# A change to a kernel

A Trainium2 kernel in Tile. Each change is traced through the code before it is run; then its result is given, and at the end why.

## The inputs

From the reference program:

~~~python
D_MODEL = 1024
BATCH = 1
SEQ = 256
DEPTH = 1
ROPE_THETA = 10000.0
NORM_EPS = 1e-6
GN_EPS = 1e-5
RET_HEADS = 4
RET_DK = 64
RET_DV = 128
RET_CHUNK = 128
NSA_HEADS = 8
NSA_KV_HEADS = 2
NSA_DK = 64
NSA_GROUP = NSA_HEADS // NSA_KV_HEADS
CMP_BLOCK = 32
CMP_STRIDE = 16
CMP_HID = 256
SLC_BLOCK = 64
SLC_TOPK = 16
SLC_LOCAL = 2
WINDOW = 512
NSA_QBLOCK = 128
SEL_BIG = 1e9
NEG = -1e30
D_RET = RET_HEADS * RET_DV
D_NSA = NSA_HEADS * NSA_DK
D_MIX = D_RET + D_NSA
RET_QK = RET_HEADS * RET_DK
NSA_KV = NSA_KV_HEADS * NSA_DK
NSA_GATES = 3 * NSA_HEADS
SPLITS = [RET_QK, RET_QK, D_RET, D_RET, D_NSA] + [NSA_KV] * 6 + [NSA_GATES]
IN_COLS = sum(SPLITS)
D_FF = 2816
CONV_WIDTH = 3
HGRN_HEADS = 8
HGRN_DK = 128
HGRN_DV = D_MODEL // HGRN_HEADS
HGRN_KEY_WIDTH = HGRN_HEADS * HGRN_DK
HGRN_WIDTH = HGRN_HEADS * HGRN_DV
HGRN_CHUNK = 64
HYENA_WIDTH = D_MODEL
HYENA_SHORT = 3
HYENA_BANDS = 16
HYENA_EMB = 1 + 2 * HYENA_BANDS
HYENA_FILTER_HIDDEN = 64
PEER_HEADS = 8
def setup_inputs(seed=0):
    out = dict(first_inputs(seed))
    for name, value in second_inputs(seed + 1).items():
        if name != "x":
            out[name + "_2"] = value
    return out
def setup_inputs(seed=0):
    import zlib
    import numpy as np
    out = dict(_drawn_inputs(seed))
    spreads = {}
    factors = {'ret_gn_w': 3.49,
     'cmp_k_pos': 46.385,
     'cmp_v_pos': 5.25,
     'norm_mix_post': 3.033,
     'norm_ffn_pre': 3.095,
     'norm_ffn_post': 4.147,
     'norm_mix_g_2': 7.52,
     'hgrn_lb_logits_2': 8.0,
     'hgrn_norm_g_2': 41.799,
     'hyena_conv_b_2': 31.188,
     'filt_w1_2': 3.268,
     'filt_b1_2': 8.0,
     'filt_freq1_2': 8.0,
     'filt_w2_2': 3.158,
     'filt_b2_2': 8.0,
     'filt_freq2_2': 8.0,
     'filt_w3_2': 2.987,
     'filt_decay_2': 8.0,
     'norm_ffn_g_2': 50.008,
     'norm_final_g_2': 22.667}
    for name, (base, spread) in spreads.items():
        noise = np.random.default_rng([zlib.crc32(name.encode()), seed]).standard_normal(out[name].shape)
        drawn = base * np.exp(spread * noise) if base else spread * noise
        out[name] = __import__('jax').numpy.asarray(drawn.astype(out[name].dtype))
    for name, factor in factors.items():
        out[name] = (out[name] * factor).astype(out[name].dtype)
    return out
~~~

## The kernel

This version passes the check below. Parts that the changes do not touch are left out, as marked.

~~~python
import math
from contextlib import ExitStack
import numpy as np
import concourse.bass as bass
import concourse.tile as tile
from concourse import mybir
from concourse._compat import with_exitstack
import concourse._compat as _compat
def _warn_once_fixed(msg, *args, **kwargs):
    kwargs.pop("level", None)
    pass
_compat.warn_once_per_call_stack = _warn_once_fixed
_compat.log.warn_once_per_call_stack = _warn_once_fixed
try:
    import concourse.bass as _b
    _b.log.warn_once_per_call_stack = _warn_once_fixed
except Exception:
    pass
F32 = mybir.dt.float32
F32R = mybir.dt.float32r
BF = mybir.dt.bfloat16
I32 = mybir.dt.int32
U32 = mybir.dt.uint32
AF = mybir.ActivationFunctionType
OP = mybir.AluOpType
AX = mybir.AxisListType
PS = bass.MemoryType.PSUM
T = 256
D = 1024
NEG = -1e30
def _consts():
# ... lines 32 to 40 left out
    def rope(pos):
        ang = (pos.astype(f)[None, :] * inv[(p % 32)][:, None]).astype(f)
        return np.cos(ang).astype(f), (np.sin(ang) * sign[:, None]).astype(f)
# ... lines 44 to 50 left out
    dec = np.where(diff[:, None, :] >= 0,
                   np.exp(lg[None, :, None].astype(np.float64) * np.maximum(diff, 0)[:, None, :]), 0.0)
    c["decay"] = (dec * 0.125).astype(f).reshape(128, 1024)
    t = np.arange(T).reshape(2, 128).T
    valid = (np.arange(16)[None, None, :] * 16 + 31 <= t[:, :, None]) & (np.arange(16) < 15)
# ... lines 56 to 105 left out
    def pack_a(w, cols):
        wc = w[:, np.concatenate(cols)].reshape(8, 128, len(cols), 128)
        return np.ascontiguousarray(wc.transpose(2, 1, 0, 3)).reshape(len(cols), 128, 1024)
    def pack_b(w):
        k, n = w.shape
        wc = w.reshape(k // 256, 2, 128, n // 512, 512)
        return np.ascontiguousarray(wc.transpose(3, 0, 2, 1, 4)).reshape(n // 512, k // 256, 128, 1024)
# ... lines 113 to 172 left out
def tile_block(ctx: ExitStack, tc: tile.TileContext, a, out):
    nc = tc.nc
    E = ctx.enter_context
    cons = E(tc.tile_pool(name="cons", bufs=1))
    wp = E(tc.tile_pool(name="wp", bufs=1))
    hpool = E(tc.tile_pool(name="hT", bufs=1))
    xst = ExitStack()
    act = xst.enter_context(tc.tile_pool(name="act", bufs=1))
    psum = E(tc.tile_pool(name="psum", bufs=1, space=PS))
    NRAW, NHI = 4, 3
    def pmm(shape, dt=F32):
        return psum.tile(shape, dt, name="mm", bufs=4)
    def pax(shape, dt=F32):
        return psum.tile(shape, dt, name="ax", bufs=4)
    ident = cons.tile([128, 128], F32, name="ident")
    mhalf = cons.tile([128, 8], F32, name="mhalf")
    nc.vector.memset(mhalf, -0.5)
    def f32(ap):
        return ap.bitcast(F32)
    sides = []
    def pump(n):
        while n > 0 and sides:
            try:
                next(sides[0])
                n -= 1
            except StopIteration:
                sides.pop(0)
    def beside(gen):
        sides.append(gen)
        return gen
    def finish(gen):
        while gen in sides:
            pump(1)
    def flush():
        pump(1 << 30)
    def zipped(*gens):
        gens = list(gens)
        while gens:
            for g in list(gens):
                try:
                    yield next(g)
                except StopIteration:
                    gens.remove(g)
    cnt = [0]
    def chunk(src, n=1024, pool_lo=0.0, gate=None):
        r = wp.tile([128, n], F32, name="wraw", bufs=NRAW)
        nc.sync.dma_start(r, src)
        hi = wp.tile([128, n], F32R, name="whi", bufs=NHI)
        if gate is not None:
            nc.vector.tensor_copy(hi[:, 0:1], gate[0][:, 0:1])
        nc.scalar.activation(hi, r, AF.Copy)
        lo = wp.tile([128, n], F32R, name="wlo", bufs=3)
        if gate is not None:
            nc.vector.tensor_copy(lo[:, 0:1], gate[1][:, 0:1])
        cnt[0] += 1
        eng = nc.gpsimd if (cnt[0] * pool_lo) % 1.0 + pool_lo >= 1.0 else nc.vector
        eng.tensor_tensor(lo, r, f32(hi), OP.subtract)
        return hi, lo
    def split(hi, lo, src):
        nc.scalar.activation(hi, src, AF.Copy)
        nc.vector.tensor_tensor(lo, src, f32(hi), OP.subtract)
    def lin_a(ps, w, xs, pool=None):
        (wh, wl), (xh, xl) = w, xs
        for k in range(8):
            s = slice(k * 128, k * 128 + 128)
            nc.tensor.matmul(ps, wh[:, s], xh[:, k, :], start=(k == 0), stop=False)
            nc.tensor.matmul(ps, wh[:, s], xl[:, k, :], start=False, stop=False)
        for k in range(8):
            s = slice(k * 128, k * 128 + 128)
            nc.tensor.matmul(ps, wl[:, s], xh[:, k, :], start=False, stop=(k == 7))
    def lin_b(ps2, w, xs, k0, nk, first, last, n=512, tiles=(0, 1)):
        (wh, wl), (xh, xl) = w, xs
        for i in tiles:
            ti = slice(i * 128, i * 128 + 128)
            for q, (wt, xt) in enumerate(((wh, xh), (wh, xl), (wl, xh))):
                for k in range(nk):
                    nc.tensor.matmul(ps2[i], xt[:, k0 + k, ti], wt[:, k * n:(k + 1) * n],
                                     start=(first and q == 0 and k == 0),
                                     stop=(last and q == 2 and k == nk - 1))
    def bcast_row(name):
        src = a[name]
        t = act.tile([128, D], F32, name="nw", bufs=2)
        nc.sync.dma_start(t, bass.AP(tensor=src.tensor, offset=src.offset, ap=[[0, 128], [1, D]]))
        return t
    def rstd_of(ss, n, scale, eps):
        nc.vector.tensor_scalar(ss, ss, scale, eps, op0=OP.mult, op1=OP.add)
        r = cons.tile([128, n], F32, name="rstd", bufs=4)
        nc.gpsimd.tensor_tensor(r, ss, mhalf[:, :n], OP.pow)
        return r
    junk = act.tile([128, D], BF, name="junk")
    def rstd_sum(ss):
        nc.vector.tensor_tensor(ss[:, 0:1], ss[:, 0:1], ss[:, 1:2], OP.add)
        return rstd_of(ss[:, 0:1], 1, 1.0 / D, 1e-6)
    def square_sum(ss, h, src):
        nc.scalar.activation(junk[:, :512], src, AF.Square, accum_out=ss[:, h:h + 1])
    def half(h):
        return slice(h * 512, h * 512 + 512)
    class Norm:
        def __init__(self, x, nw):
            self.x, self.nw = x, nw
            self.hi = hpool.tile([128, 8, T], F32R, name="hThi", bufs=1)
            self.lo = hpool.tile([128, 8, T], F32R, name="hTlo", bufs=1)
            self.ss, self.xw, self.dg = {}, {}, {}
        def square(self, i, h):
            if i not in self.ss:
                self.ss[i] = cons.tile([128, 2], F32, name="ss", bufs=4)
            square_sum(self.ss[i], h, self.x[:, i, half(h)])
        def weigh(self, i):
            self.xw[i] = act.tile([128, D], F32, name="xn", bufs=2)
            for h in range(2):
                nc.vector.tensor_tensor(self.xw[i][:, half(h)], self.x[:, i, half(h)], self.nw[:, half(h)], OP.mult)
        def ready(self, i):
            r = rstd_sum(self.ss[i])
            self.dg[i] = act.tile([128, 128], F32, name="diag", bufs=2)
            nc.vector.tensor_scalar(self.dg[i], ident, r, None, op0=OP.mult)
        def turn(self, i):
            ti = slice(i * 128, i * 128 + 128)
            for h in range(2):
                p = pax([128, 4, 128])
                for k in range(4):
                    kk = h * 4 + k
                    nc.tensor.matmul(p[:, k, :], self.xw[i][:, kk * 128:kk * 128 + 128], self.dg[i],
                                     start=True, stop=True)
                split(self.hi[:, h * 4:h * 4 + 4, ti], self.lo[:, h * 4:h * 4 + 4, ti], p)
    class Post:
        def __init__(self, x, nw, norm):
            self.x, self.nw, self.norm = x, nw, norm
            self.ss, self.y = {}, {}
        def piece(self, i, h, ps):
            if i not in self.ss:
                self.ss[i] = cons.tile([128, 2], F32, name="ssp", bufs=2)
                self.y[i] = act.tile([128, D], F32, name="xn", bufs=2)
            square_sum(self.ss[i], h, ps)
            nc.vector.tensor_tensor(self.y[i][:, half(h)], ps, self.nw[:, half(h)], OP.mult)
        def finish(self, i):
            r = rstd_sum(self.ss[i])
            for h in range(2):
                xh = self.x[:, i, half(h)]
                nc.vector.scalar_tensor_tensor(xh, self.y[i][:, half(h)], r, xh, op0=OP.mult, op1=OP.add)
                self.norm.square(i, h)
            self.norm.weigh(i)
            self.norm.ready(i)
    drm = E(tc.tile_pool(name="dram", bufs=1, space=bass.MemoryType.DRAM))
    kfd = drm.tile([8, 128, 512], F32, name="kfd")
    abs_, dftws = [], []
    def filters(fp):
        dftw = fp.tile([128, 2, 2, 128], F32, name="dftw")
        nc.sync.dma_start(dftw, a["dft"][:, 0:512].rearrange("p (c i f) -> p c i f", c=2, i=2))
        dftws.append(dftw)
        tcol = fp.tile([128, 4], F32, name="ftcol")
        nc.sync.dma_start(tcol, a["tcol"])
        fvec = fp.tile([64, 4], F32, name="fvec")
        nc.sync.dma_start(fvec, a["fvec"])
        fw1 = fp.tile([33, 64], F32, name="fw1")
        nc.sync.dma_start(fw1, a["fw1"])
        fw2 = fp.tile([64, 64], F32, name="fw2")
        nc.sync.dma_start(fw2, a["fw2"])
        zT = fp.tile([33, T], F32, name="zT")
        nc.sync.dma_start(zT, a["zT"])
        hid = zT
        for l, wt in enumerate((fw1, fw2)):
            p = pax([128, T])
            nc.tensor.matmul(p[:64], wt, hid, start=True, stop=True)
            y = fp.tile([64, T], F32, name="siny")
            nc.vector.tensor_scalar(y, p[:64], fvec[:, 2 * l:2 * l + 1], fvec[:, 2 * l + 1:2 * l + 2],
                                    op0=OP.add, op1=OP.mult)
            n = fp.tile([64, T], F32, name="sinn", bufs=1)
# ... lines 340 to 347 left out
            hid = fp.tile([64, T], F32, name=f"fhid{l}")
# ... lines 349 to 351 left out
        for j in range(8):
            w3 = fp.tile([64, 2, 128], F32, name="fw3", bufs=2)
            nc.sync.dma_start(w3, a["fw3"][j].rearrange("p (d c) -> p d c", d=2))
            dec = fp.tile([128, 2, 128], F32, name="fdec", bufs=2)
# ... lines 356 to 360 left out
            win = fp.tile([128, 2, 2, 128], F32, name="fwin", bufs=1)
# ... lines 362 to 367 left out
            ab = fp.tile([128, 2, 2, 128], F32, name="fab", bufs=4)
            nc.gpsimd.tensor_tensor(ab[:, 0], win[:, :, 1], win[:, :, 0], OP.add)
            nc.gpsimd.tensor_tensor(ab[:, 1], win[:, :, 1], win[:, :, 0], OP.subtract)
            abs_.append(ab)
            yield
    def spectra(fp):
        for j in range(8):
# ... lines 375 to 379 left out
            od = fp.tile([128, 2, 2, 128], F32, name="fod", bufs=2)
            nc.scalar.activation(od, pk, AF.Copy)
            kf = fp.tile([128, 2, 2, 128], F32, name="fkf", bufs=1)
            nc.gpsimd.tensor_tensor(kf[:, 0], od[:, 0], od[:, 1], OP.add)
            nc.gpsimd.tensor_tensor(kf[:, 1], od[:, 0], od[:, 1], OP.subtract)
            nc.sync.dma_start(kfd[j], kf.rearrange("p a b c -> p (a b c)"))
            yield
    warm = act.tile([128, 512], BF, name="nw", bufs=2)
    nc.gpsimd.memset(warm, 0.0)
    wps = pax([128, 512])
    for _ in range(16):
        nc.tensor.matmul(wps, warm[:, :128], warm, start=True, stop=True)
    x = act.tile([128, 2, D], F32, name="x", bufs=1)
# ... lines 393 to 410 left out
    fpool = fst.enter_context(tc.tile_pool(name="filt", bufs=1))
    filt, specs = filters(fpool), spectra(fpool)
    def way_out(src, nk, xT, post, ahead, aside):
        for hf in range(2):
            pp = [pmm([128, 512]) for _ in range(2)]
            n = nk - hf * NHI
            for c in range(n):
                w = ahead.pop(0) if ahead else chunk(src[hf, c])
                lin_b(pp, w, xT, c * 2, 2, c == 0, c == nk - 1)
                aside(hf, c)
            if hf == 0:
                for i in range(2):
                    post.piece(i, 0, pp[i])
        flush()
        ws = [(c, chunk(src[1, c])) for c in range(n, nk)]
        for i in range(2):
# ... lines 427 to 430 left out
    def turned(nrm):
        next(specs)
        nrm.turn(0)
        for _ in range(3):
            next(specs)
        nrm.turn(1)
        return nrm.hi, nrm.lo
    b1 = ExitStack()
    pool = b1.enter_context(tc.tile_pool(name="b1", bufs=1))
    rope = pool.tile([128, 672], F32, name="rope")
    perm, cosT, sinT = rope[:, 0:128], rope[:, 128:384], rope[:, 384:640]
    ccos, csin = rope[:, 640:656], rope[:, 656:672]
    decay = pool.tile([128, 4, T], F32, name="decay")
    nsac = pool.tile([128, 232], F32, name="nsac")
# ... lines 445 to 447 left out
    cmask = pool.tile([128, 128], BF, name="cmask")
    identb = pool.tile([128, 128], BF, name="identb")
    gnw = pool.tile([128, 4], F32, name="gnw")
    qk = pool.tile([128, 10, T], F32, name="qk")
    silT = pool.tile([128, 4, T], F32, name="silT")
    vb = pool.tile([128, 2, 768], F32, name="vb")
    gate = pool.tile([128, 2, 24], F32, name="gate")
    mixT = (pool.tile([128, 8, T], F32R, name="mixhi"), pool.tile([128, 8, T], F32R, name="mixlo"))
    kc = pool.tile([128, 2, 128], F32, name="kc")
    nc.gpsimd.memset(kc, 0.0)
    vch = pool.tile([128, 8, 64], F32, name="vch")
    flat = {}
    for s in "kv":
        pos = pool.tile([128, 2, 16], F32, name=f"pos{s}")
        fl = pool.tile([128, 16, 2, 16], F32, name=f"flat{s}")
        nc.gpsimd.memset(fl, 0.0)
        flat[s] = (fl, pos)
    def tables():
        nc.sync.dma_start(rope, a["rope"])
        yield
        nc.sync.dma_start(decay, a["decay"].rearrange("p (h t) -> p h t", h=4))
        nc.sync.dma_start(nsac, a["nsa"])
        nc.sync.dma_start(gnw, a["gnw"])
        for s in "kv":
            nc.sync.dma_start(flat[s][1], a[f"c{s}pos"].rearrange("p (b j) -> p b j", b=2))
        nc.vector.tensor_copy(identb, ident)
        nc.vector.tensor_copy(cmask, nsac[:, 0:128])
        yield
    def rope_to(dst, src_ps, n, cos, sin):
        q = pool.tile([128, T], F32, name="qraw", bufs=2)
        nc.scalar.activation(q[:, :n], src_ps, AF.Copy)
        late.append((rope_rest, (dst, q, n, cos, sin)))
    def catch_up():
        while late:
            f, args = late.pop(0)
            f(*args)
    late = []
    def rope_rest(dst, q, n, cos, sin):
        p2 = pax([128, T])
        nc.tensor.matmul(p2[:, :n], perm, q[:, :n], start=True, stop=True)
        t1 = pool.tile([128, T], F32, name="rt1", bufs=2)
        nc.gpsimd.tensor_tensor(t1[:, :n], q[:, :n], cos, OP.mult)
        t2 = pool.tile([128, T], F32, name="rt2", bufs=2)
        nc.vector.tensor_tensor(t2[:, :n], p2[:, :n], sin, OP.mult)
        nc.vector.tensor_tensor(dst, t1[:, :n], t2[:, :n], OP.add)
    def proj_v():
        pv = [[pmm([128, 512]) for _ in range(2)] for _ in range(2)]
        for k in range(8):
            wh, wl = pre[k] if k < 2 else chunk(a["wb1"][k], 792)
            for i in range(2):
                ti = slice(i * 128, i * 128 + 128)
# ... lines 499 to 502 left out
            if k > 2:
                pump(1)
        for i in range(2):
            nc.scalar.activation(gate[:, i, :], pv[i][1][:, 256:280], AF.Sigmoid)
            nc.vector.tensor_copy(vb[:, i, 0:512], pv[i][0])
            nc.vector.tensor_copy(vb[:, i, 512:768], pv[i][1][:, 0:256])
    def proj(j, bank=pmm):
        w = chunk(a["wa1"][j])
        ps = bank([128, T])
        lin_a(ps, w, hT)
        catch_up()
        if j < 10:
            rope_to(qk[:, j, :], ps, T, cosT, sinT)
        elif j < 12:
            fl, pos = flat["kv"[j - 10]]
            v = ps.rearrange("p (n a b) -> p a n b", a=8, b=2)
            for g in range(2):
                gs_ = slice(g * 64, g * 64 + 64)
                for par in range(2):
                    for half in range(2):
                        hs = slice(half * 8, half * 8 + 8)
                        nc.vector.tensor_tensor(
                            fl[par * 64:par * 64 + 64, hs, g, 0:15], v[gs_, :, half:half + 15, par],
                            pos[gs_, par, hs].unsqueeze(2).to_broadcast([64, 8, 15]), OP.add)
        else:
            h = j - 12
            nc.scalar.activation(decay[:, h, :], ps, AF.Copy)
            nc.vector.tensor_scalar(silT[:, h, :], ps, gnw[:, h:h + 1], None, op0=OP.mult)
    def compress():
        hidT, w2 = {}, {}
        for s in "kv":
            fl, pos = flat[s]
            ph = pax([128, 256])
            for c in range(4):
                w1 = wp.tile([128, 4, 256], F32, name="wraw", bufs=NRAW)
# ... lines 538 to 542 left out
            part = pool.tile([128, 256], F32, name="hidp")
# ... lines 544 to 546 left out
            for c in range(2):
                nc.tensor.matmul(pt[:, c, :], part[:, c * 128:c * 128 + 128], stack, start=True, stop=True)
            hidT[s] = pool.tile([128, 2, 2, 16], F32, name=f"hidT{s}")
            nc.scalar.activation(hidT[s].rearrange("p c g n -> p c (g n)"), pt, AF.Gelu_apprx_tanh)
            w2[s] = pool.tile([128, 2, 64], F32, name=f"w2{s}")
            nc.sync.dma_start(w2[s], a[f"c{s}w2"].rearrange("p (c d) -> p c d", c=2))
            yield
        pk = pax([128, 32])
        for dup in range(2):
            for c in range(2):
                nc.tensor.matmul(pk[dup * 64:dup * 64 + 64], w2["k"][:, c, :],
                                 hidT["k"][:, c].rearrange("p g n -> p (g n)"), start=(c == 0), stop=(c == 1))
        ct = pool.tile([128, 2, 16], F32, name="ct")
        st = pool.tile([128, 2, 16], F32, name="st")
        nc.gpsimd.tensor_copy(ct, ccos.unsqueeze(1).to_broadcast([128, 2, 16]))
        nc.gpsimd.tensor_copy(st, csin.unsqueeze(1).to_broadcast([128, 2, 16]))
        fl2 = lambda t: t.rearrange("p g n -> p (g n)")
        rope_to(kc[:, :, 0:16], pk.rearrange("p (g n) -> p g n", g=2), 32, ct, st)
        yield
        catch_up()
        pvc = pax([128, 64])
        hv4 = pool.tile([128, 2, 2, 4, 16], F32, name="hv4")
        for c in range(2):
            nc.vector.tensor_copy(hv4[:, c], hidT["v"][:, c].unsqueeze(2).to_broadcast([128, 2, 4, 16]))
            nc.tensor.matmul(pvc, hv4[:, c].rearrange("p g r n -> p (g r n)"), w2["v"][:, c, :],
                             start=(c == 0), stop=(c == 1))
        nc.vector.tensor_tensor(vch, pvc.unsqueeze(1).to_broadcast([128, 8, 64]),
                                hmask.unsqueeze(2).to_broadcast([128, 8, 64]), OP.mult)
        yield
    ret = []
    ROWS = (slice(0, 64), slice(64, 128))
    def retain():
        s0 = pool.tile([128, 4, T], F32, name="rs0")
        s1 = pool.tile([128, 4, 128], F32, name="t2k", bufs=2)
        for dst, t0, n in ((s0, 0, T), (s1, 128, 128)):
            p = [pax([128, 2, n]) for _ in range(2)]
            for pr in range(2):
                for hh, q in enumerate(ROWS):
                    nc.tensor.matmul(p[hh][:, pr, :], qk[q, 2 + pr, t0:t0 + 128], qk[q, pr, t0:t0 + n],
                                     start=True, stop=True)
            for hh in range(2):
                nc.vector.tensor_tensor(dst[:, hh::2, :], p[hh], decay[:, hh::2, 0:n], OP.mult)
            yield
        for i in range(2):
            po = pax([128, 4, 128])
            for h in range(4):
                nc.tensor.matmul(po[:, h, :], s0[:, h, i * 128:i * 128 + 128], vb[:, 0, h * 128:h * 128 + 128],
                                 start=True, stop=(i == 0))
                if i:
                    nc.tensor.matmul(po[:, h, :], s1[:, h, :], vb[:, 1, h * 128:h * 128 + 128],
                                     start=False, stop=True)
            mu = pool.tile([128, 4], F32, name="mu", bufs=2)
            nc.vector.tensor_reduce(mu, po, AX.X, OP.add)
            nc.vector.tensor_scalar(mu, mu, 1.0 / 128, None, op0=OP.mult)
            cen = pool.tile([128, 4, 128], F32, name="cen", bufs=2)
            nc.vector.tensor_tensor(cen, po, mu.unsqueeze(2).to_broadcast([128, 4, 128]), OP.subtract)
            sq = pool.tile([128, 4, 128], F32, name="t2k", bufs=2)
            nc.scalar.activation(sq, cen, AF.Square)
            va = pool.tile([128, 4], F32, name="va", bufs=2)
            nc.vector.tensor_reduce(va, sq, AX.X, OP.add)
            r = rstd_of(va, 4, 1.0 / 128, 1e-5)
            nc.vector.tensor_tensor(cen, cen, r.unsqueeze(2).to_broadcast([128, 4, 128]), OP.mult)
            ret.append(cen)
            yield
    def retain_out():
        for _ in range(4):
            yield
        for i in range(2):
            pt = pax([128, 4, 128])
            for h in range(4):
                nc.tensor.transpose(pt[:, h, :], ret[i][:, h, :], ident)
            ti = slice(i * 128, i * 128 + 128)
            y = pool.tile([128, 4, 128], F32, name="t2k", bufs=2)
            nc.vector.tensor_tensor(y, pt, silT[:, :, ti], OP.mult)
            split(mixT[0][:, 0:4, ti], mixT[1][:, 0:4, ti], y)
            yield
    ecs, pcTs, pOs, sms, PTs = {}, {}, {}, {}, {}
    def attend_cmp(i, bank=pax):
        ti = slice(i * 128, i * 128 + 128)
        ec = pool.tile([128, 8, 16], F32, name="ec", bufs=2)
        pc = [bank([128, 4, 128]) for _ in range(2)]
        for b in range(4):
            for g, q in enumerate(ROWS):
                nc.tensor.matmul(pc[g][:, b, :], qk[q, 4 + b, ti], kc[q, g, :], start=True, stop=True)
        for g in range(2):
            nc.vector.tensor_tensor(ec[:, g * 4:g * 4 + 4], pc[g][:, :, 0:16],
                                    nvalid[:, i].unsqueeze(1).to_broadcast([128, 4, 16]), OP.add)
        yield
        cm = pool.tile([128, 8], F32, name="cm", bufs=2)
        nc.vector.tensor_reduce(cm, ec, AX.X, OP.max)
        nc.vector.tensor_tensor(ec, ec, cm.unsqueeze(2).to_broadcast([128, 8, 16]), OP.subtract)
        nc.scalar.activation(ec, ec, AF.Exp, scale=0.125)
        nc.vector.tensor_tensor(ec, ec, valid[:, i].unsqueeze(1).to_broadcast([128, 8, 16]), OP.mult)
        nc.vector.tensor_reduce(cm, ec, AX.X, OP.add)
        nc.vector.tensor_scalar(cm, cm, 1e-30, None, op0=OP.max)
        nc.vector.reciprocal(cm, cm)
        nc.vector.tensor_tensor(cm, cm, gate[:, i, 0:8], OP.mult)
        nc.vector.tensor_tensor(ec, ec, cm.unsqueeze(2).to_broadcast([128, 8, 16]), OP.mult)
        ecs[i] = ec
        yield
    def turn_cmp(i):
        ec = ecs[i]
        pct = pax([128, 128])
        nc.tensor.transpose(pct, ec.rearrange("p h n -> p (h n)"), ident)
        pcTs[i] = pool.tile([128, 128], F32, name="pcT", bufs=2)
        nc.vector.tensor_copy(pcTs[i], pct)
        yield
    def scores(i, bp):
        ti = slice(i * 128, i * 128 + 128)
        n = (i + 1) * 128
        if bp == 0:
            sms[i] = [pool.tile([128, 2, 4, 2], F32, name=nm_, bufs=2) for nm_ in ("sm", "nm", "mx")]
        sm, nm, mx = sms[i]
        PT = pool.tile([128, 2, 2, 2, T], F32, name="P", bufs=2)
        PTs[i, bp] = PT
        bs = slice(bp * 2, bp * 2 + 2)
        for bb in range(2):
            b = bp * 2 + bb
            ps = [pax([128, 2, T]) for _ in range(2)]
            for g, q in enumerate(ROWS):
                nc.tensor.matmul(ps[g][:, :, :n], qk[q, 4 + b, ti], qk[q, 8:10, 0:n], start=True, stop=False)
            for p in ps:
                nc.tensor.matmul(p[:, :, n - 128:n], identb, cmask.unsqueeze(1).to_broadcast([128, 2, 128]),
                                 start=False, stop=True)
            for g, p in enumerate(ps):
                nc.vector.tensor_reduce(mx[:, g, b, :], p[:, :, :n], AX.X, OP.max)
                nc.vector.tensor_scalar(nm[:, g, b, :], mx[:, g, b, :], -0.125, None, op0=OP.mult)
                for j in range(2):
                    nc.scalar.activation(PT[:, g, bb, j, :n], p[:, j, :n], AF.Exp, bias=nm[:, g, b, j:j + 1],
                                         scale=0.125, accum_out=sm[:, g, b, j:j + 1])
                yield
        nc.vector.tensor_scalar(sm[:, :, bs], sm[:, :, bs], 1e-30, None, op0=OP.max)
        nc.vector.reciprocal(sm[:, :, bs], sm[:, :, bs])
        for g in range(2):
            nc.vector.tensor_tensor(
                sm[:, g, bs], sm[:, g, bs],
                gate[:, i, 8:24].rearrange("p (j h) -> p h j", j=2)[:, g * 4 + bp * 2:g * 4 + bp * 2 + 2], OP.mult)
        for g in range(2):
            for bb in range(2):
                (nc.gpsimd if bb else nc.vector).tensor_tensor(
                    PT[:, g, bb, :, :n], PT[:, g, bb, :, :n],
                    sm[:, g, bp * 2 + bb, :].unsqueeze(2).to_broadcast([128, 2, n]), OP.mult)
        yield
    def values(i, bp, bank=pmm):
        ti = slice(i * 128, i * 128 + 128)
        PT = PTs[i, bp]
        if bp == 0:
            pOs[i] = pmm([128, 4, 128])
        pO = pOs[i]
        bs = slice(bp * 2, bp * 2 + 2)
        units = [(j, s) for j in range(2) for s in range(i + 1)]
        prev = None
        for u in range(len(units) + 1):
            cur = None
            if u < len(units):
                j, s = units[u]
                p = bank([128, 2, 2, 128])
                for g in range(2):
                    for bb in range(2):
                        nc.tensor.transpose(p[:, g, bb, :], PT[:, g, bb, j, s * 128:s * 128 + 128], ident)
                tt = pool.tile([128, 2, 2, 128], F32, name="PTt", bufs=2)
                if u % 2 == 0:
                    nc.scalar.activation(tt, p, AF.Copy)
                else:
                    nc.vector.tensor_copy(tt, p)
                cur = (j, s, tt)
            if prev:
                j, s, tt = prev
                c0 = 512 + j * 128
                for g, q in enumerate(ROWS):
                    nc.tensor.matmul(pO[q, bs, :], vb[:, s, c0 + g * 64:c0 + g * 64 + 64], tt[:, g],
                                     start=(u == 1), stop=False)
            prev = cur
            yield
        for b in range(bp * 2, bp * 2 + 2):
            for g, q in enumerate(ROWS):
                nc.tensor.matmul(pO[q, b, :], vch[:, g * 4 + b, :], pcTs[i], start=False, stop=(b % 2 == 1))
        if bp == 1:
            split(mixT[0][:, 4:8, ti], mixT[1][:, 4:8, ti], pO)
        yield
    beside(tables())
    proj_v()
    flush()
    proj(10, pax)
    proj(11, pax)
    beside(compress())
    for j in (0, 2, 1, 3):
        proj(j)
        pump(2)
    catch_up()
    beside(retain())
    for j in (8, 9, 4, 5, 6, 7):
        proj(j)
        pump(3)
        if j in (8, 4):
            next(filt)
    flush()
    proj(12)
    proj(13)
    next(filt)
    for group, j in ((zipped(attend_cmp(0), attend_cmp(1, pmm), scores(0, 0)), 14),
                     (zipped(scores(0, 1), values(0, 0), turn_cmp(0), turn_cmp(1)), 15),
                     (zipped(scores(1, 0), values(0, 1)), 0),
                     (zipped(scores(1, 1), values(1, 0), retain_out()), 0)):
        beside(group)
        if j == 14:
            flush()
            proj(j, pax)
        elif j == 15:
            pump(6)
            next(filt)
            flush()
            proj(j, pax)
            nc.scalar.activation(decay, decay, AF.Sigmoid)
            nc.gpsimd.tensor_tensor(silT, silT, decay, OP.mult)
        else:
            flush()
            next(filt)
    ahead = [chunk(a["wo1"][0, 0]), chunk(a["wo1"][0, 1])]
    nw = bcast_row("norm_mix_post")
    beside(values(1, 1, pax))
    nrm = Norm(x, bcast_row("norm_ffn_pre"))
    post = Post(x, nw, nrm)
    def aside(hf, c):
        if hf == 0:
            pump(3)
            if c == 1:
                flush()
    way_out(a["wo1"], 4, mixT, post, ahead, aside)
    b1.close()
    hT = turned(nrm)
    with tc.tile_pool(name="ffn", bufs=1) as pool:
        cw = pool.tile([128, 44, 3], F32, name="cw")
        nc.sync.dma_start(cw, a["fconv"].rearrange("p (b k) -> p b k", k=3))
        gT = (pool.tile([128, 22, T], F32R, name="ghi"), pool.tile([128, 22, T], F32R, name="glo"))
        for j in range(22):
            ys = []
            for s in range(2):
                b = 2 * j + s
                w = chunk(a["wup"][b], pool_lo=0.4 if b >= 4 else 0.0, gate=nrm.dg if b == 0 else None)
                ps = pmm([128, T])
                lin_a(ps, w, hT)
                y = pool.tile([128, T], F32, name="y", bufs=4)
                nc.scalar.activation(y, ps, AF.Copy, scale=cw[:, b, 2:3])
                nc.vector.scalar_tensor_tensor(y[:, 1:], ps[:, :T - 1], cw[:, b, 1:2], y[:, 1:],
                                               op0=OP.mult, op1=OP.add)
                nc.vector.scalar_tensor_tensor(y[:, 2:], ps[:, :T - 2], cw[:, b, 0:1], y[:, 2:],
                                               op0=OP.mult, op1=OP.add)
                ys.append(y)
            gl = pool.tile([128, T], F32, name="gl", bufs=1)
            nc.scalar.activation(gl, ys[0], AF.Gelu_apprx_tanh)
            gv = pool.tile([128, T], F32, name="gv", bufs=2)
            nc.vector.tensor_tensor(gv, gl, ys[1], OP.mult)
            split(gT[0][:, j, :], gT[1][:, j, :], gv)
        beside(filt)
        nw = bcast_row("norm_ffn_post")
        nrm = Norm(x, bcast_row("norm_mix_g_2"))
        way_out(a["wdn"], 11, gT, Post(x, nw, nrm), [], lambda hf, c: pump(c % 2))
    hT = turned(nrm)
    fst.close()
    mx = ExitStack()
    pool = mx.enter_context(tc.tile_pool(name="mix", bufs=1))
    dft = pool.tile([128, 2, 2, 2, 128], F32, name="dft")
    nc.sync.dma_start(dft, a["dft"].rearrange("p (d c i f) -> p d c i f", d=2, c=2, i=2))
    yaT = (pool.tile([128, 8, T], F32R, name="yahi"), pool.tile([128, 8, T], F32R, name="yalo"))
    ybT = (pool.tile([128, 8, T], F32R, name="ybhi"), pool.tile([128, 8, T], F32R, name="yblo"))
    small = pool.tile([128, 128], F32, name="small")
    hconv = small[:, 0:96].rearrange("p (j s k) -> p j s k", j=8, s=3)
    hbias, hng = small[:, 96:104], small[:, 104:105]
    nc.sync.dma_start(small[:, 0:96], a["hconv"])
    nc.sync.dma_start(hbias, a["hbias"])
    nc.sync.dma_start(hng, a["hng"])
    lbl = pool.tile([128, 2, 8], F32, name="lbl")
    nc.sync.dma_start(lbl, a["lbl"].rearrange("p (r h) -> p r h", r=2))
    lb = pool.tile([128, 2, 8], F32, name="lb")
    lm = pool.tile([128, 8], F32, name="lm")
    nc.vector.tensor_tensor(lm, lbl[:, 0], lbl[:, 1], OP.max)
    nc.vector.tensor_tensor(lbl, lbl, lm.unsqueeze(1).to_broadcast([128, 2, 8]), OP.subtract)
    nc.scalar.activation(lbl, lbl, AF.Exp)
    nc.vector.tensor_tensor(lm, lbl[:, 0], lbl[:, 1], OP.add)
    nc.vector.reciprocal(lm, lm)
    nc.vector.tensor_tensor(lb[:, 0], lbl[:, 0], lm, OP.mult)
    nc.vector.tensor_scalar(lb[:, 1], lb[:, 0], -1.0, 1.0, op0=OP.mult, op1=OP.add)
    hg = ExitStack()
    hp = hg.enter_context(tc.tile_pool(name="hgrn", bufs=1))
    lvm = hp.tile([128, 2, 5, 16], BF, name="lvm")
    lt = hp.tile([128, 160], F32, name="lt")
    nc.sync.dma_start(lt, a["lvmask"])
    nc.vector.tensor_copy(lvm.rearrange("p d l t -> p (d l t)"), lt)
    S = hp.tile([128, 2, 4, 128], F32, name="S")
    Sd = hp.tile([128, 2, 4, 32], F32, name="Sd")
    S_x = [hp.tile([128, 4, 128], F32, name=f"Sx{dr}") for dr in range(2)]
    def gated(dst, ps, n):
        sg = hp.tile([128, 512], F32, name="hsg", bufs=2)
        nc.scalar.activation(sg[:, :n], ps, AF.Sigmoid)
        nc.vector.tensor_tensor(dst, ps, sg[:, :n], OP.mult)
    def tree(q, fk):
        QA = [hp.tile([128, 4, T], F32, name=f"QA{dr}") for dr in range(2)]
        TT = [hp.tile([128, 4, T], F32, name=f"TT{dr}") for dr in range(2)]
        KB, Tm, off = [k for _, k in fk], [f for f, _ in fk], [0, 0]
        tiles = [(i, h) for i in range(2) for h in range(4)]
        nc.gpsimd.tensor_tensor(TT[0], KB[0], KB[1], OP.add)
        for dr in range(2):
            nc.vector.tensor_tensor(QA[dr], q, Tm[dr], OP.mult)
        yield
        def within(p, k, x):
            for i, h in tiles:
                for b in range(4):
                    t = slice(i * 128 + b * 32, i * 128 + b * 32 + 32)
                    nc.tensor.matmul(p[b * 32:b * 32 + 32, i, h, :], k[:, h, t], x[:, h, t], start=True, stop=True)
# ... lines 857 to 860 left out
        for l in range(8):
            m = 1 << l
            if l < 5:
# ... lines 864 to 866 left out
                for dr in range(2):
# ... lines 868 to 870 left out
                    nc.vector.copy_predicated(sub(Sd), msk.unsqueeze(1).to_broadcast([128, 8, nb, m]), sub(p[:, dr]))
            elif l < 7:
                p = pax([128, 2, 4, m])
                nb = 128 // m
# ... lines 875 to 879 left out
                for b in range(nb):
                    c = b ^ 1
                    nc.scalar.activation(S[b * m:b * m + m, :, :, c * m:c * m + m], p[b * m:b * m + m], AF.Copy)
            else:
                for dr in range(2):
                    p = pax([128, 4, 128])
# ... lines 886 to 889 left out
                for b in range(4):
                    c = slice(b * 32, b * 32 + 32)
                    nc.gpsimd.tensor_copy(S[c, :, :, c], Sd[c])
                yield
                return
# ... lines 895 to 909 left out
    def outs(gq, i, vt, og):
# ... lines 911 to 917 left out
        sq = hp.tile([128, 4, 128], F32, name="hsg", bufs=2)
        nc.scalar.activation(sq, po, AF.Square)
        va = hp.tile([128, 4], F32, name="ova", bufs=2)
        nc.vector.tensor_reduce(va, sq, AX.X, OP.add)
        r = rstd_of(va, 4, 1.0 / 128, 1e-6)
        on = hp.tile([128, 4, 128], F32, name="on", bufs=2)
# ... lines 924 to 935 left out
    def hgrn_proj(gq, kind):
        if kind == 0:
            hg_state["q"], hg_state["fk"] = hp.tile([128, 4, T], F32, name="hq", bufs=1), []
        else:
            hg_state["fk"].append((hp.tile([128, 4, T], F32, name=f"hf{kind - 1}", bufs=1),
                                   hp.tile([128, 4, T], F32, name=f"hk{kind - 1}", bufs=1)))
        for h in range(4):
            hd = gq * 4 + h
            b = gq * 12 + kind * 4 + h
            w = chunk(a["wa2"][b], gate=nrm.dg if b == 0 else None)
            ps = pmm([128, T])
            lin_a(ps, w, hT)
            if kind == 0:
                gated(hg_state["q"][:, h, :], ps, T)
            else:
                F, KB = hg_state["fk"][kind - 1]
                sp = hp.tile([128, 512], F32, name="hsg", bufs=2)
                nc.scalar.activation(sp[:, :T], ps, AF.Sigmoid)
                nc.scalar.activation(sp[:, T:], ps, AF.Sigmoid, scale=-1.0)
                nc.scalar.activation(F[:, h, :], sp[:, :T], AF.Identity, scale=lb[:, 1, hd:hd + 1],
                                     bias=lb[:, 0, hd:hd + 1])
                nc.scalar.activation(KB[:, h, :], sp[:, T:], AF.Copy, scale=lb[:, 1, hd:hd + 1])
            pump(2)
    def hgrn_values(gq):
        vt = hp.tile([128, 2, 512], F32, name="hv", bufs=1)
        og = hp.tile([128, 2, 512], F32, name="hog", bufs=1)
        for which in range(2):
            pp = [pmm([128, 512]) for _ in range(2)]
            for c in range(4):
                w = chunk(a["wb2"][which * 2 + gq, c])
                lin_b(pp, w, hT, c * 2, 2, c == 0, c == 3)
                pump(1)
            for i in range(2):
                if which == 0:
                    nc.scalar.activation(vt[:, i, :], pp[i], AF.Copy)
                else:
                    gated(og[:, i, :], pp[i], 512)
        return vt, og
    gt = [[act.tile([128, D], F32, name=nm, bufs=2) for _ in range(2)] for nm in ("nw", "xn")]
    def gates(gi):
        for hf in range(2):
            pp = [pmm([128, 512]) for _ in range(2)]
            for c in range(4):
                w = chunk(a["wb2"][4 + gi * 2 + hf, c])
                lin_b(pp, w, hT, c * 2, 2, c == 0, c == 3)
                pump(1)
            for i in range(2):
                nc.scalar.activation(gt[gi][i][:, half(hf)], pp[i], AF.Sigmoid)
    def hyena(j, xs):
        split2 = lambda t: t.rearrange("p (s a) -> p a s", a=2)
        u = pool.tile([128, 2, 128], F32, name="hu", bufs=2)
# ... lines 987 to 995 left out
        ut = pool.tile([128, 2, 128], F32, name="hut", bufs=1)
# ... lines 997 to 1005 left out
        od = pool.tile([128, 2, 128], F32, name="hod", bufs=1)
        nc.scalar.activation(od, pu[:, 1], AF.Copy)
        X = pool.tile([128, 2, 2, 128], F32, name="hb", bufs=3)
        nc.vector.tensor_tensor(X[:, 0], pu[:, 0], od, OP.add)
        nc.vector.tensor_tensor(X[:, 1], pu[:, 0], od, OP.subtract)
        t1 = pool.tile([128, 2, 2, 128], F32, name="hb", bufs=3)
        t2 = pool.tile([128, 2, 2, 128], F32, name="hb", bufs=3)
# ... lines 1013 to 1015 left out
        Y = pool.tile([128, 2, 2, 128], F32, name="hb", bufs=3)
        nc.vector.tensor_tensor(Y[:, :, 0], t1[:, :, 0], t1[:, :, 1], OP.subtract)
        nc.vector.tensor_tensor(Y[:, :, 1], t2[:, :, 0], t2[:, :, 1], OP.add)
        Z = pool.tile([128, 2, 2, 128], F32, name="hb", bufs=3)
# ... lines 1020 to 1026 left out
    def load_kf(j):
        kf = pool.tile([128, 2, 2, 128], F32, name="kf", bufs=2)
        nc.sync.dma_start(kf.rearrange("p a b c -> p (a b c)"), kfd[j])
        return kf
    def hyena_out():
        split2 = lambda t: t.rearrange("p (s a) -> p a s", a=2)
        j, xs, u, Z = outs_.pop(0)
        py = pax([128, 2, 128])
        for i in range(2):
            for ri in range(2):
                nc.tensor.matmul(py[:, i, :], Z[:, i, ri, :], dft[:, 1, ri, i, :], start=(ri == 0), stop=(ri == 1))
        y = pool.tile([128, T], F32, name="hyy", bufs=1)
        nc.vector.scalar_tensor_tensor(u, u, hbias[:, j:j + 1], py, op0=OP.mult, op1=OP.add)
        nc.vector.tensor_tensor(split2(y), u, split2(xs[0]), OP.mult)
        split(ybT[0][:, j, :], ybT[1][:, j, :], y)
    def hyena_proj(j):
# ... lines 1043 to 1045 left out
        for s in range(3):
            w = chunk(a["wa2"][24 + 3 * j + s])
            ps = pmm([128, T])
            lin_a(ps, w, hT)
            pump(2)
            y = pool.tile([128, T], F32, name=f"hy{s}", bufs=3 if s == 0 else 2)
            cw = hconv[:, j, s]
# ... lines 1053 to 1055 left out
            xs.append(y)
        hy_gens.append(beside(hyena(j, xs)))
    hy_gens = []
    vo = {}
# ... lines 1060 to 1064 left out
    hyena_proj(2)
    tree_ = beside(tree(hg_state["q"], hg_state["fk"]))
    vo[0] = hgrn_values(0)
    beside(zipped(*(outs(0, i, *vo[0]) for i in range(2))))
    gates(0)
    hgrn_proj(1, 0)
# ... lines 1071 to 1074 left out
    hyena_proj(4)
    flush()
    tree_ = beside(tree(hg_state["q"], hg_state["fk"]))
    vo[1] = hgrn_values(1)
    beside(zipped(*(outs(1, i, *vo[1]) for i in range(2))))
    gates(1)
    hyena_proj(5)
    hyena_proj(6)
    hyena_proj(7)
    flush()
    hyena_out()
    hg.close()
    with tc.tile_pool(name="mrg", bufs=1) as mp:
        mT = (mp.tile([128, 8, T], F32R, name="mThi"), mp.tile([128, 8, T], F32R, name="mTlo"))
        for hf in range(2):
            hs = slice(hf * 512, hf * 512 + 512)
            pp = {}
            for bi, (wn, yT) in enumerate((("w_branch_a_2", yaT), ("w_branch_b_2", ybT))):
                pp[bi] = [pmm([128, 512]) for _ in range(2)]
                for c in range(4):
                    w = chunk(a[wn][hf, c])
# ... lines 1096 to 1107 left out
        for hf in range(2):
            hs = slice(hf * 512, hf * 512 + 512)
            pp = [pmm([128, 512]) for _ in range(2)]
            for c in range(4):
                w = chunk(a["w_out_2"][hf, c])
# ... lines 1113 to 1119 left out
    mx.close()
    acc = [[pmm([128, 512]) for _ in range(2)] for _ in range(2)]
    for i in range(2):
        for hf in range(2):
# ... lines 1124 to 1128 left out
    pc = E(tc.tile_pool(name="peer", bufs=1))
    iota = pc.tile([128, 128, 4], BF, name="iota")
    nc.gpsimd.iota(iota, pattern=[[1, 128], [0, 4]], base=0, channel_multiplier=0, allow_small_or_imprecise_dtypes=True)
    iota1 = pc.tile([128, 128], BF, name="iota1")
    nc.gpsimd.iota(iota1, pattern=[[1, 128]], base=0, channel_multiplier=0, allow_small_or_imprecise_dtypes=True)
    i1T = pc.tile([128, T, 4], BF, name="i1T")
    i2T = pc.tile([128, T], BF, name="i2T")
    gT = pc.tile([128, 3, T], BF, name="gTt")
    NG0 = 48
    gs = [None, None]
    g0 = E(tc.tile_pool(name="gs0", bufs=1))
    gs[0] = g0.tile([128, NG0, T], F32, name="gs0")
    def gs_of(i1):
        return gs[0][:, i1, :] if i1 < NG0 else gs[1][:, i1 - NG0, :]
    def halves(b):
        r = [(0, min(b, NG0), 0)]
        if b > NG0:
            r.append((0, b - NG0, 1))
        return r
    def rests(b):
        return [(b - NG0, 128 - NG0, 1)] if b < 128 else []
    CAND = [(0, 1, 16), (1, 1, 8), (2, 1, 5), (3, 1, 4), (4, 1, 3), (5, 3, 2), (8, 8, 1)]
    NCD = 50
    tk = ExitStack()
    tp = tk.enter_context(tc.tile_pool(name="topk", bufs=1))
    subk = tp.tile([128, 16, 128], F32, name="subk")
    nc.sync.dma_start(subk, a["subk"].rearrange("p (h n) -> p h n", h=16))
    rows = tp.tile([128, 3, 16, 8], BF, name="rows")
    sizes = [nb for _, na, nb in CAND for _ in range(na)]
    for r in range(16):
        nc.gpsimd.memset(rows[:, 0, r], float(sum(sizes[:r])))
        nc.gpsimd.memset(rows[:, 1, r], float(sizes[r - 1] if r else 0))
        nc.gpsimd.memset(rows[:, 2, r], float(r))
    xz = [tp.tile([128, 2, 17, 8], BF, name=f"xz{i}") for i in range(2)]
    for i in range(2):
        nc.gpsimd.memset(xz[i][:, :, 0], 0.0)
    s16 = [tp.tile([128, 8, 2, 16], F32, name=f"s16{i}") for i in range(2)]
    x16 = [tp.tile([128, 8, 2, 16], U32, name=f"x16{i}") for i in range(2)]
    def first_tops(z, sc):
        h, pp_ = z // 2, z % 2
        for r in range(2):
            for i in range(2):
                v8, x8 = s16[i][:, h, pp_, r * 8:r * 8 + 8], x16[i][:, h, pp_, r * 8:r * 8 + 8]
                nc.vector.max(v8, sc[:, i, :])
                nc.vector.max_index(x8, v8, sc[:, i, :])
                if r == 0:
                    nc.vector.match_replace(sc[:, i, :], v8, sc[:, i, :], -3.0e38)
    def key_scores(z, qh):
        p = pax([128, 2, 128])
        for i in range(2):
            nc.tensor.matmul(p[:, i, :], qh[:, i * 128:i * 128 + 128], subk[:, z, :], start=True, stop=True)
        sc = tp.tile([128, 2, 128], F32, name="sc", bufs=3)
        nc.scalar.activation(sc, p, AF.Copy)
        first_tops(z, sc)
    qhs = []
    for z in range(16):
        w = chunk(a["wq"][z], pool_lo=1.0 if z else 0.0)
        ps = pax([128, T])
        lin_a(ps, w, hT)
        if qhs:
            key_scores(z - 1, qhs.pop())
        qh = tp.tile([128, T], F32, name="qh", bufs=2)
        nc.scalar.activation(qh, ps, AF.Copy)
        qhs.append(qh)
    def topk():
# ... lines 1194 to 1198 left out
        def total(dst, mark, w):
            m = tp.tile(steps, BF, name="sums", bufs=2)
            nc.vector.tensor_tensor(m, mark, w.unsqueeze(2).to_broadcast(steps), OP.mult)
            n = 8
            while n > 1:
                m2 = tp.tile([128, n, 16, 8], BF, name=f"sums{n}")
                mm = m.rearrange("p (n two) k h -> p n two k h", two=2)
                nc.vector.tensor_tensor(m2, mm[:, :, 0], mm[:, :, 1], OP.add)
                m, n = m2, n // 2
            nc.vector.tensor_tensor(dst, m[:, 0], m[:, 1], OP.add)
        for i in range(2):
            cs = tp.tile([128, 8, NCD], F32, name="cs")
# ... lines 1211 to 1219 left out
            ts = tp.tile([128, 8, 16], F32, name="ts", bufs=2)
            px = tp.tile([128, 8, 16], U32, name="px")
# ... lines 1222 to 1230 left out
            sx = tp.tile([128, 8, 16], F32, name="sx", bufs=2)
            nc.vector.tensor_tensor(sx, ts, ts[:, :, 0].unsqueeze(2).to_broadcast([128, 8, 16]), OP.subtract)
            pb = tp.tile([128, 16, 8], BF, name="pb")
            nc.vector.tensor_copy(pb, px.rearrange("p h k -> p k h"))
            nc.vector.tensor_copy(xz[i][:, :, 1:], x16[i].rearrange("p h s k -> p s k h"))
            dx = tp.tile([128, 2, 16, 8], BF, name="dx")
            nc.vector.tensor_tensor(dx, xz[i][:, :, 1:], xz[i][:, :, :16], OP.subtract)
            yield
            fi = tp.tile([128, 2, 16, 8], F32, name="fi", bufs=2)
            mark = tp.tile(steps, BF, name="mark", bufs=2)
# ... lines 1241 to 1243 left out
            start = tp.tile([128, 16, 8], BF, name="start")
# ... lines 1245 to 1249 left out
            mark = tp.tile(steps, BF, name="mark", bufs=2)
# ... lines 1251 to 1256 left out
            sm = tp.tile([128, 8], F32, name="smx")
            sk = tp.tile([128, 16, 8], F32, name="sk", bufs=2)
# ... lines 1259 to 1264 left out
        for i in range(2):
# ... lines 1266 to 1273 left out
            rest = tp.tile([128, 128], F32, name="grest")
# ... lines 1275 to 1282 left out
    def u_blocks(b0, n, per):
        for i1 in range(b0, b0 + n):
# ... lines 1285 to 1288 left out
            if t:
                gl = oh[0].tile([128, T], F32, name="gl", bufs=1)
# ... lines 1291 to 1293 left out
                nc.vector.tensor_tensor(g[:, :t], g[:, :t], gl[:, :t], OP.mult)
            else:
                nc.scalar.activation(g, ps, AF.Gelu_apprx_tanh)
            done["blocks"] = i1 + 1
            pump(per(i1 - b0))
    def weigh():
        def prep(t0):
# ... lines 1301 to 1304 left out
            o1 = oh[0].tile([128, 2, 4, 128], BF, name="o1", bufs=2)
# ... lines 1306 to 1308 left out
            o2 = oh[0].tile([128, 3, 2, 128, 4], BF, name="o2", bufs=2)
# ... lines 1310 to 1335 left out
    def v_blocks(last):
        def terms(i1):
            aa = oh[0].tile([128, 2, T], F32R, name="aa", tag="o1", bufs=2)
            ah, al = aa[:, 0], aa[:, 1]
            split(ah, al, gs_of(i1))
            wh, wl = chunk(a["pv"][i1])
            return (wh, ah), (wh, al), (wl, ah)
        def add(i, hf, wt, at, stop=False):
            nc.tensor.matmul(acc[i][hf], at[:, i * 128:i * 128 + 128], wt[:, hf * 512:hf * 512 + 512],
                             start=False, stop=stop)
# ... lines 1346 to 1351 left out
        for i in range(2):
            for hf in range(2):
                for n, (wt, at) in enumerate(both):
                    add(i, hf, wt, at, n == 5)
                last(i, hf)
    beside(topk())
    u_blocks(0, NG0, lambda k: 1)
    flush()
    tk.close()
    g1 = E(tc.tile_pool(name="gs1", bufs=1))
    gs[1] = g1.tile([128, 128 - NG0, T], F32, name="gs1")
    oh[0] = E(tc.tile_pool(name="oh", bufs=1))
    beside(weigh())
    u_blocks(NG0, 128 - NG0, lambda k: min(33, (k + 1) * 33 // 79) - min(33, k * 33 // 79))
    flush()
    ys = [oh[0].tile([128, 1536], F32, name="o2", bufs=2) for _ in range(2)]
    nwf = [y[:, D:] for y in ys]
# ... lines 1369 to 1371 left out
    ss = cons.tile([128, 2, 2], F32, name="ssf")
    sq = oh[0].tile([128, 512], BF, name="gl", bufs=1)
    def last(i, hf):
        hs, y = slice(hf * 512, hf * 512 + 512), ys[i]
        nc.scalar.activation(sq, acc[i][hf], AF.Square, accum_out=ss[:, i, hf:hf + 1])
        nc.vector.tensor_tensor(y[:, hs], acc[i][hf], nwf[hf], OP.mult)
        if hf == 0:
            return
        nc.vector.tensor_tensor(ss[:, i, 0:1], ss[:, i, 0:1], ss[:, i, 1:2], OP.add)
        r = rstd_of(ss[:, i, 0:1], 1, 1.0 / D, 1e-6)
        nc.vector.tensor_scalar(y[:, :512], y[:, :512], r, None, op0=OP.mult)
        nc.scalar.activation(y[:, 512:D], y[:, 512:D], AF.Copy, scale=r)
        for h, eng in ((0, nc.sync), (1, nc.scalar)):
            eng.dma_start(out[i * 128:i * 128 + 128, h * 512:h * 512 + 512], y[:, h * 512:h * 512 + 512])
    v_blocks(last)
def kernel(**inputs):
# ... lines 1388 to 1393 left out
    for name, v in prepare(inputs).items():
        v = np.ascontiguousarray(v)
        arrays[f"in_{name}_dram"] = v
        aps[name] = nc.dram_tensor(f"in_{name}_dram", v.shape, _mybir.dt.from_np(v.dtype), kind="ExternalInput").ap()
    out = nc.dram_tensor("out_0_dram", (T, D), _mybir.dt.float32, kind="ExternalOutput").ap()
# ... lines 1399 to 1403 left out
~~~

## The check

Each version is built for the chip and then run in the instruction-level simulator with its race detector on. The run must end, and the outputs must be finite and agree with the reference within bounds. A version can fail by a data race, a semaphore race, a deadlock, NaN or inf, wrong values, a read of memory that it has not written, or a refusal by the build. The simulator fills memory that was never written with NaN and refuses most reads of bytes that still belong to an earlier tile. Tile gives a tile its slot at its first write; tiles of one tag take their slots in the order in which the code first writes them, while other ready work may be reordered; a deadlock over slots is found when the kernel is built.

## Change 1, to the kernel above

~~~diff
--- before.py
+++ after.py
@@ -609,8 +609,6 @@
             ret.append(cen)
             yield
     def retain_out():
-        for _ in range(4):
-            yield
         for i in range(2):
             pt = pax([128, 4, 128])
             for h in range(4):
@@ -741,27 +739,20 @@
         if j in (8, 4):
             next(filt)
     flush()
-    proj(12)
-    proj(13)
     next(filt)
-    for group, j in ((zipped(attend_cmp(0), attend_cmp(1, pmm), scores(0, 0)), 14),
-                     (zipped(scores(0, 1), values(0, 0), turn_cmp(0), turn_cmp(1)), 15),
-                     (zipped(scores(1, 0), values(0, 1)), 0),
-                     (zipped(scores(1, 1), values(1, 0), retain_out()), 0)):
+    for group, j in ((zipped(attend_cmp(0), attend_cmp(1, pmm), scores(0, 0)), 12),
+                     (zipped(scores(0, 1), values(0, 0), turn_cmp(0), turn_cmp(1)), 13),
+                     (zipped(scores(1, 0), values(0, 1)), 14),
+                     (zipped(scores(1, 1), values(1, 0)), 15)):
         beside(group)
-        if j == 14:
-            flush()
-            proj(j, pax)
-        elif j == 15:
-            pump(6)
+        flush()
+        if j > 12:
             next(filt)
-            flush()
-            proj(j, pax)
-            nc.scalar.activation(decay, decay, AF.Sigmoid)
-            nc.gpsimd.tensor_tensor(silT, silT, decay, OP.mult)
-        else:
-            flush()
-            next(filt)
+        proj(j, pax)
+    nc.scalar.activation(decay, decay, AF.Sigmoid)
+    nc.gpsimd.tensor_tensor(silT, silT, decay, OP.mult)
+    beside(retain_out())
+    flush()
     ahead = [chunk(a["wo1"][0, 0]), chunk(a["wo1"][0, 1])]
     nw = bcast_row("norm_mix_post")
     beside(values(1, 1, pax))
~~~

### Trace

1. The diff, hunk by hunk.
 - `retain_out` loses its four leading yields. It touches `ret`, PSUM tag `ax`, tag `t2k`, `silT` and `mixT[..][:, 0:4]`.
 - `proj(12)` and `proj(13)`, which stood after the `flush()` that ends the q/k projections, are removed. They use an `mm` bank, `decay[:, 0:2]`, `silT[:, 0:2]` and the list `late`.
 - The four groups now carry j = 12, 13, 14, 15, and `retain_out()` leaves group four.
 - Each trip is now `beside`, `flush`, `next(filt)` if j > 12, `proj(j, pax)`. The `pump(6)` is gone.
 - The sigmoid of `decay` and the product into `silT` follow the loop. Then come `beside(retain_out())` and `flush()`.

2. Does `retain_out` still find its inputs? `ret.append(cen)` runs twice in `retain`. That generator is registered before the loop over (8,9,4,5,6,7) and drained by that loop's pumps and the following `flush()`. `cen` has bufs=2 and exactly two tiles, both kept until the transposes. `t2k` is written in the order s1, sq, sq, y, y, and the first three have had their readers emitted. The four yields carried no data, so their removal closes on `ret` having length 2.

3. `silT` and `decay`: `proj` writes `decay[:, h, :]` and `silT[:, h, :]` for h = j - 12, so trips 12 to 15 cover h = 0 to 3. `nc.scalar.activation(decay, decay, AF.Sigmoid)` comes after all four trips, and the `nc.gpsimd.tensor_tensor` on `silT` has SBUF operands only. The last reader of the old decay table is `retain` (`decay[:, hh::2, 0:n]`), fully emitted before the first group. Overwriting is ordered by tile history. This place is sound.

4. `next(filt)` count: before, two in the loop, one after it, one at j == 15 and two in the else arm, 6 in all. After, two, one, and three for j = 13, 14, 15, again 6. The number of `fab` tiles waiting on `spectra` is unchanged.

5. PSUM slots: each `flush()` emits the whole group before `proj(j, pax)`, so the `ax` tiles of that group already have their readers in the code. `proj` takes one `ax` tile, read by ScalarE and VectorE. `pOs[0]` holds one `mm` slot from `values(0, 0)` until the split at the end of `values(0, 1)`, leaving three for its rotating transposes. `pOs[1]` is held into `way_out` with two `pp` tiles, 3 of 4 slots. The proj calls moved to `ax` do not add to that. No cycle over slots appears.

6. `mixT[..][:, 0:4]` for `way_out`: the flush after `beside(retain_out())` emits both i = 0 and i = 1 before `ahead`. With c = 0, `lin_b` reads k0 = 0, 1 and finds them written. Blocks 4 to 7 for i = 1 come from `values(1, 1, pax)`, with pumps and the flush at c == 1 as before.

7. What else did the removed `proj(12)` do? Its body has `lin_a(ps, w, hT)` and then `catch_up()`. `late` is filled by `rope_to`: `late.append((rope_rest, (dst, q, n, cos, sin)))`. Only `rope_rest` writes the destination, through `nc.vector.tensor_tensor(dst, t1[:, :n], t2[:, :n], OP.add)`. Within `proj(j)`, `catch_up()` stands before `rope_to(qk[:, j, :], ...)`, so each projection finishes its predecessor's rope if that is still in `late`.

8. Running the loop (8, 9, 4, 5, 6, 7):
 - Before it, the explicit `catch_up()` empties `late`, which held j = 3.
 - proj(8) leaves {8}.
 - proj(9) finishes 8 and leaves {9}.
 - proj(4) leaves {4}.
 - proj(6) finishes 5 and leaves {6}.
 - proj(7) finishes 6 and leaves {7}.
 After the loop `late` holds the entry for `qk[:, 7, :]`, and those bytes have no writer yet.

9. Can anything else empty `late` before group one? `catch_up` is called in `proj`, once explicitly before `beside(retain())`, and in `compress`. `compress` is first in `sides` and gets 2 × 4 = 8 pumps before `retain` is added, then up to 3 × 6 = 18 more. Its printed yields are four. Lines 538 to 542 and 544 to 546 are left out; one yield per w1 block would make 12, which is still used up early in the second loop. Its `catch_up()` would have to be the 24th resume or later to catch entry 7, and the shown structure is far from that. `retain` has no call to `catch_up`. The `next(filt)` calls run filter code, whose printed lines never touch `late`.

10. Before the change, the first statement after the flush was `proj(12)`, whose `catch_up()` wrote `qk[:, 7, :]`. Now the first trip does `beside(group)` and `flush()`, emitting `attend_cmp(0)`, `attend_cmp(1, pmm)` and `scores(0, 0)` in full, and only then `proj(12, pax)`.

11. Who reads block 7 in group one? `attend_cmp(0)` runs `for b in range(4)` with `nc.tensor.matmul(pc[g][:, b, :], qk[q, 4 + b, ti], kc[q, g, :], ...)`. At b = 0, 1, 2 it reads blocks 4, 5, 6, which are written. At b = 3 it reads `qk[0:64, 7, 0:128]` and then `qk[64:128, 7, 0:128]`, with the only write traced later in program order. `attend_cmp(1)` does the same for columns 128 to 255. `scores(0, 0)` has b = 0, 1 and reads blocks 4, 5, 8 and 9, all written.

12. Does Tile repair that? Its dependencies follow program order: the matmul comes first and the `rope_rest` write afterwards, so the edge is a write after a read. The matmul must therefore run before the write. `qk` has one buffer, and nothing else, such as a memset, touches block 7. The tile has its slot from other blocks' writes, so allocation does not stop on it. The stationary operand of that matmul holds never-written bytes, NaN in the simulator.

13. Weighing: slots, the decay/silT order, filter count and `mixT` coverage hold. The fault is the deferred rope of block 7, flushed only by the removed `proj(12)`. It is certain on every schedule and is met at the b = 3 matmul of `attend_cmp(0)`. NaN further down would be a consequence, so the forecast is a read of never-written memory, with NaN as the nearest alternative label.

Verdict before the run: it reads memory that it has not written, or goes out of bounds (chance of passing: 3 in 100).

### Result

The version read memory that it had not written, or went out of bounds.

~~~text
RuntimeError: Attempt to read data for sbuf tensor qk_180 (id: 34) accessed memory that's uninitialized
~~~

## Trying a fix

Steps 7 to 12 of the trace found this fault. The message's qk_180 is the tile `qk`, whose block 7 is still queued in `late` when `attend_cmp(0)` reads it at b = 3. A repair can supply that `catch_up()` before the first group, where it also serves `attend_cmp(1, pmm)`.

~~~diff
--- before.py
+++ after.py
@@ -740,4 +740,5 @@
             next(filt)
     flush()
+    catch_up()
     next(filt)
     for group, j in ((zipped(attend_cmp(0), attend_cmp(1, pmm), scores(0, 0)), 12),
~~~

The added call writes `qk[:, 7, :]` ahead of every read in the groups, and the later calls in `proj` then find `late` empty. It takes one `ax` slot, read at once by VectorE, and one turn each of `rt1` and `rt2`, just as the removed `proj(12)` did. The risk is a fault in the moved projections or in `retain_out` that the early stop hid; the slot and filter counts of the trace make that unlikely. Chance of passing: 92 in 100.

The patched version passed the check.

The run confirms that no reader in the groups now meets an unwritten `qk`, and that the moved projections and `retain_out` pass; the patched version was not run on a chip. The patch cures the fault: the deferred write now precedes its readers. No line of the change is given up. By the code, the call could as well stand right after the loop over (8, 9, 4, 5, 6, 7), before its `flush()`; that place was not run.

## Why change 1 failed

The deciding rule is that a writer must be emitted before its reader, since Tile keeps the program order of the two. It comes from how Tile records dependencies; the check supplies the rule against reading unwritten bytes. Before the change the `catch_up()` inside `proj(12)` protected these reads. `flush()` does not stand in for it, because it drains only `sides`.

A chip would be harmed too (not run): the matmul would take leftover SBUF bytes as block 7's queries, so the compressed branch would be wrong.

The trace in hindsight. Steps 7 to 12 decided it, and their conclusion holds. The counts hold on recount: six `next(filt)` calls before and after, and 8 + 15 = 23 pumps before the entry for block 7 exists, so a catch in `compress` would need the 24th resume or later. Step 9 rested partly on left-out lines of `compress`. The result settles that doubt, because `qk` was unwritten at a read. The simulator refused the read before any NaN result, in line with the forecast of step 13. No second fault showed. The patched version keeps `retain_out` without its four yields and all four projections in the groups, which bears out steps 2 to 6 as far as the check goes.

To carry over. When a call is moved or removed in a kernel that defers work in a Python list, check which pending entries that call used to drain, and whether any reader emitted before the next drain needs one of them. A flush of one queue need not drain another.
